# A change to a kernel

A Trainium2 kernel in raw Bass. Each change is traced through the code before it is run; then its result is given, and at the end why.

## The inputs

From the reference program:

~~~python
D_MODEL = 1024
BATCH = 1
SEQ = 1024
DEPTH = 1
D_POOL = D_MODEL
POOL_WINDOWS = (2, 4, 8, 16)
POOL_GROUPS = len(POOL_WINDOWS)
POOL_GROUP_WIDTH = D_POOL // POOL_GROUPS
D_SSM = D_MODEL
SSM_GROUP = 16
SSM_GROUPS = D_SSM // SSM_GROUP
SSM_STATE = 64
DT_MIN = 1e-3
DT_MAX = 1e-1
RMS_EPS = 1e-6
IN_SPLITS = (D_POOL, 2 * D_POOL, 2 * D_POOL + D_SSM, 2 * D_POOL + 2 * D_SSM,
             2 * D_POOL + 2 * D_SSM + D_MODEL)
IN_COLS = 2 * D_POOL + 2 * D_SSM + 2 * D_MODEL
kernel_name = 'hybrid_pool_s5_gated_block'
_drawn_inputs = setup_inputs
def setup_inputs(seed: int = 0) -> dict:
    key = jax.random.key(seed)
    ks = jax.random.split(key, 24)
    f32 = jnp.float32
    def nrm(k, shape, s):
        return jax.random.normal(k, shape, f32) * s
    G, P, H = SSM_GROUPS, SSM_STATE, SSM_GROUP
    n_idx = jnp.arange(P, dtype=f32)
    return {
        'x': nrm(ks[0], (BATCH, SEQ, D_MODEL), 1.0),
        'c': nrm(ks[1], (BATCH, D_MODEL), 1.0),
        'w_ada': nrm(ks[2], (DEPTH, D_MODEL, 3 * D_MODEL), 0.5 * D_MODEL ** -0.5),
        'b_ada': nrm(ks[3], (DEPTH, 3 * D_MODEL), 0.02),
        'norm_pre': 1.0 + nrm(ks[4], (DEPTH, D_MODEL), 0.02),
        'norm_post': 1.0 + nrm(ks[5], (DEPTH, D_MODEL), 0.02),
        'w_in': nrm(ks[6], (DEPTH, D_MODEL, IN_COLS), D_MODEL ** -0.5),
        'pool_w': nrm(ks[7], (DEPTH, POOL_GROUPS, POOL_GROUP_WIDTH, POOL_GROUP_WIDTH),
                      POOL_GROUP_WIDTH ** -0.5),
        'pool_scale': 1.0 + nrm(ks[8], (DEPTH, D_POOL), 0.02),
        'ssm_a_re': -0.5 + nrm(ks[9], (DEPTH, G, P), 0.01),
        'ssm_a_im': math.pi * n_idx + nrm(ks[10], (DEPTH, G, P), 0.01),
        'ssm_log_dt': jax.random.uniform(ks[11], (DEPTH, G), f32,
                                         math.log(DT_MIN), math.log(DT_MAX)),
        'ssm_b_re': nrm(ks[12], (DEPTH, G, P, H), (2 * H) ** -0.5),
        'ssm_b_im': nrm(ks[13], (DEPTH, G, P, H), (2 * H) ** -0.5),
        'ssm_c_re': nrm(ks[14], (DEPTH, G, H, P), P ** -0.5),
        'ssm_c_im': nrm(ks[15], (DEPTH, G, H, P), P ** -0.5),
        'ssm_d': nrm(ks[16], (DEPTH, G, H), 0.5),
        'glu_w': nrm(ks[17], (DEPTH, D_SSM, D_SSM), D_SSM ** -0.5),
        'glu_b': nrm(ks[18], (DEPTH, D_SSM), 0.02),
        'w_branch_pool': nrm(ks[19], (DEPTH, D_POOL, D_MODEL), D_POOL ** -0.5),
        'w_branch_ssm': nrm(ks[20], (DEPTH, D_SSM, D_MODEL), D_SSM ** -0.5),
        'w_out': nrm(ks[21], (DEPTH, D_MODEL, D_MODEL), D_MODEL ** -0.5),
    }
def setup_inputs(seed=0):
    import zlib
    import numpy as np
    out = dict(_drawn_inputs(seed))
    spreads = {}
    factors = {'norm_pre': 6.655,
     'norm_post': 22.46,
     'pool_scale': 25.821,
     'ssm_a_re': 64.0,
     'ssm_a_im': 43.256,
     'ssm_log_dt': 50.68,
     'ssm_b_re': 61.04,
     'ssm_b_im': 61.2,
     'ssm_c_re': 59.496,
     'ssm_c_im': 61.12,
     'glu_w': 6.216,
     'glu_b': 64.0}
    for name, (base, spread) in spreads.items():
        noise = np.random.default_rng([zlib.crc32(name.encode()), seed]).standard_normal(out[name].shape)
        drawn = base * np.exp(spread * noise) if base else spread * noise
        out[name] = __import__('jax').numpy.asarray(drawn.astype(out[name].dtype))
    for name, factor in factors.items():
        out[name] = (out[name] * factor).astype(out[name].dtype)
    return out
~~~

## The kernel

This version passes the check below. Parts that the changes do not touch are left out, as marked.

~~~python
from contextlib import ExitStack
import concourse.bass as bass
from concourse import mybir
from concourse.alu_op_type import AluOpType as ALU
ACT = mybir.ActivationFunctionType
F32 = mybir.dt.float32
F32R = mybir.dt.float32r
I32 = mybir.dt.int32
P = 128
D = 1024
KT = D // P
SEQ = 1024
CH = 8
NC = SEQ // CH
HALF = 512
G = 64
SG = 16
# ... lines 18 to 24 left out
TILE = 4096
# ... lines 26 to 50 left out
USE = {u: p for p, u in enumerate(USES)}
JOB = {u: j for j, u in enumerate(JOBS)}
# ... lines 53 to 55 left out
SPLIT = {u: s for s, u in enumerate([u for u in USES if u[0] != "ga"])}
P1, P2, P6, P5, P3, P4, P7 = range(7)
# ... lines 58 to 61 left out
S_POS = {u: n for n, u in enumerate(S_ORDER)}
W_ORDER = [(0, i) for i in range(7)]
# ... lines 64 to 73 left out
S_POS = {u: n for n, u in enumerate(S_ORDER)}
# ... lines 75 to 78 left out
W_POS = {u: n for n, u in enumerate(W_ORDER)}
OUT = range(NP + KT // 2, NP + KT)
OUT0, OUT_END = OUT[0], OUT[-1]
# ... lines 82 to 84 left out
S_ORDER += [(OUT_END, P3), (OUT_END, P4)]
S_POS = {u: n for n, u in enumerate(S_ORDER)}
# ... lines 87 to 90 left out
W_ORDER += [(OUT_END, P5), (OUT_END, P3), (OUT_END, P7), (OUT_END, P4)]
W_POS = {u: n for n, u in enumerate(W_ORDER)}
# ... lines 93 to 101 left out
for first_j, last_j in ((0, NP), (NP, OUT0), (OUT0, OUT_END + 1)):
# ... lines 103 to 108 left out
def side(j):
    return (j + (j < NP)) % 2
# ... lines 111 to 151 left out
def build(nc, x, c_d, cols_d, consts_d, a_re_d, a_im_d, log_dt_d, bc_d, w_ada_d, wstream_d, pool_d, w_out_d, out):
    ctx = ExitStack()
    with ctx:
# ... lines 155 to 159 left out
        def at(name, shape, offset, dt=F32):
            return nc.alloc_sbuf_tensor_at(name, shape, dt, offset=offset)
# ... lines 162 to 170 left out
        big = [P, KT, SEQ]
        b_shape = [P, 4, 2, 4, HALF]
        bop_at = cur[0]
        bop = new("bop", b_shape, F32R)
        ada = at("ada", b_shape, bop_at)
# ... lines 176 to 178 left out
        w_hi = [new(f"w_hi{s}", [P, KT, P], F32R) for s in range(2)]
        w_lo_at = cur[0]
        w_lo = [new(f"w_lo{s}", [P, KT, P], F32R) for s in range(2)]
        gt_at = cur[0]
        gt = [new(f"gt{s}", [P, SEQ]) for s in range(2)]
        mod_out = at("mod_out", [P, 2, D], gt_at)
        rt_at = cur[0]
        rt = [new(f"rt{s}", [P, SEQ]) for s in range(2)]
        diag = at("diag", [P, CH, P], rt_at)
        a_at = cur[0]
        b_at, c_at = a_at + 8 * TILE, a_at + 16 * TILE
        cur[0] = a_at + 24 * TILE
# ... lines 191 to 194 left out
        h_full = [at(f"h_full{k}", [P, SEQ], a_at + (2 * (k % 4) + k // 4) * TILE) for k in range(KT)]
# ... lines 196 to 199 left out
        wx_hi = at("wx_hi", [P, KT, P], c_at + 5 * TILE, F32R)
        wx_lo = at("wx_lo", [P, KT, P], rt_at + TILE, F32R)
        coef = at("coef", [P, G, CF], c_at)
        pair_raw = [at("pair_raw0", [P, 2, KT, P], c_at), at("pair_raw1", [P, 2, KT, P], raw_at)]
        pair_first = at("pair_first", [P, 2, KT, P], rt_at)
        glu_raw = at("glu_raw", [P, 2, KT, P], bop_at + 4 * TILE)
# ... lines 206 to 212 left out
        r_hi = [at("r_hi0", r_shape, c_at + 2 * TILE, F32R), at("r_hi1", r_shape, w_hi_at, F32R)]
        r_lo = [at("r_lo0", r_shape, c_at + 4 * TILE, F32R), at("r_lo1", r_shape, w_lo_at, F32R)]
        r_f = [at("r_f0", r_shape, c_at + 4 * TILE), at("r_f1", r_shape, w_lo_at)]
        glu_hi = at("glu_hi", r_shape, bop_at + 6 * TILE, F32R)
        glu_lo = at("glu_lo", r_shape, bop_at + 8 * TILE, F32R)
        glu_f = at("glu_f", r_shape, bop_at + 8 * TILE)
# ... lines 219 to 227 left out
        y_slot = at("y_slot", [P, 2, 2, 2, HALF], b_at + 4 * TILE)
        y_slot_lo = at("y_slot_lo", [P, 2, 2, 2, HALF], b_at + 4 * TILE, F32R)
        yt_f = at("yt_f", [P, 4, 2, 2, HALF], c_at)
        yt = at("yt", [P, 4, 2, 2, HALF], c_at, F32R)
        yt_hi = at("yt_hi", [P, 2, 2, 2, HALF], bop_at, F32R)
        yt_place = {1: 0, 0: 1, 3: 2, 2: 3}
        slot_place = {0: (0, 0), 2: (0, 1), 3: (1, 0), 1: (1, 1)}
        yz_new = [at(f"yz_new{n}", [P, SEQ], bop_at + (10 + n) * TILE) for n in range(6)]
        yz_new += [yz_new[1], yz_new[0]]
        ga_raw = at("ga_raw", [P, KT, KT * P], b_at)
        gx = [at("gx_low", [P, 4, 2, SEQ], a_at, F32R), at("gx_high", [P, 4, 2, SEQ], c_at, F32R)]
        def gated_part(q, k):
            return gx[k // 4][:, k % 4, q, :]
        m_f = at("m_f", big, bop_at)
        o_gated = at("o_gated", [P, D], bop_at)
        w_left = at("w_left", [P, 4, 2, 2, HALF], bop_at + 8 * TILE, F32R)
        w_slot = at("w_slot", [P, 4, 2, 2, HALF], b_at)
        w_slot_lo = at("w_slot_lo", [P, 4, 2, 2, HALF], b_at, F32R)
# ... lines 246 to 252 stand in the diff
        out_ring += [(raw_at + s * TILE, raw_at + s * TILE + half_tile) for s in range(2)]
        o_hi = [at(f"o_hi{s}", [P, HALF], hi, F32R) for s, (hi, lo) in enumerate(out_ring)]
        o_lo = [at(f"o_lo{s}", [P, HALF], lo, F32R) for s, (hi, lo) in enumerate(out_ring)]
        o_f = [at(f"o_f{s}", [P, HALF], lo) for s, (hi, lo) in enumerate(out_ring)]
        p1 = [0]
        def ssm(name, shape, dt=F32):
            t = at(name, shape, p1[0], dt)
            p1[0] += nbytes(shape)
            return t
        p1[0] = bop_at + 4 * TILE
        v = ssm("v", [P, GB, CH, SG])
        vt = ssm("vt", [P, GB, CH, SG])
# ... lines 265 to 268 left out
        assert p1[0] <= bop_at + 8 * TILE
        p1[0] = c_at + 6 * TILE
        bc = ssm("bc", [P, 5, GB, SG])
        cf = ssm("cf", [P, GB, IO])
        assert p1[0] <= c_at + 7 * TILE
        p1[0] = c_at + 7 * TILE
# ... lines 275 to 277 left out
        assert p1[0] <= c_at + 8 * TILE
        b12 = at("b12", [P, 4, HALF], bop_at + 6 * TILE)
        p1[0] = c_at
        win = ssm("win", [P, GB, P])
        u_in = [ssm("u_in0", [P, GB, NC])]
        pool_hi = ssm("pool_hi", [P, 2, SEQ], F32R)
        pool_lo = ssm("pool_lo", [P, 2, SEQ], F32R)
# ... lines 285 to 300 left out
        zp_t = [t[:, :] for t in (gt[1], rt[1], gt[0], rt[0])]
        zp_t += [t[:, :, :].rearrange("p g c -> p (g c)") for t in (cos_pa, sin_pa)]
        zp_t += [vta[:, :, :, :].rearrange("p g t h -> p (g t h)"), pu[:, :, :].rearrange("p t c -> p (t c)")[:, 0:SEQ]]
        zs_last = zp_t[6]
        pfix = ssm("pfix", [P, CH, 2])
        assert p1[0] <= c_at, p1[0]
# ... lines 307 to 314 left out
        stat = new("stat", [P, 6, 8])
# ... lines 316 to 319 left out
        y_tmp = at("y_tmp", [P, SEQ], cur[0])
# ... lines 321 to 330 left out
        ps = [psum("ps0"), psum("ps1"), psa]
        psb = psum("psb")
        def bank_of(j, i):
            even = side(j)
            if i in (P5, P3):
                return (ps[0] if even else ps[1])[:, HALF * even:HALF * even + HALF]
            if i == P2:
                return ps[1][:, HALF:D] if j else psb[:, 0:HALF]
            return ps[0][:, 0:HALF] if even else psb[:, HALF:D]
        turned = [(psa, HALF * (g // 3) + (P + SG) * (g % 3)) for g in range(6)] + [(psb, (P + SG) * g) for g in range(2)]
        xt = [ps[0], ps[1], psb, psa, psb, psa, psb, psb]
# ... lines 342 to 345 left out
        win_d = scratch("win_d", [KT, P, SEQ])
        wout_d = scratch("wout_d", [KT, P, SEQ])
        cos_d = scratch("cos_d", [KT // 2, P, SEQ])
        sin_d = scratch("sin_d", [KT // 2, P, SEQ])
        k_d = scratch("k_d", [KT, SG, GB, CH, SG])
        u_d = scratch("u_d", [KT, P, SEQ])
        y_d = scratch("y_d", [KT, P, SEQ])
        m1_d = scratch("m1_d", [KT, P, SEQ])
        gs_d = scratch("gs_d", [KT, P, SEQ])
        gp_d = scratch("gp_d", [KT, P, SEQ])
        zs_d = scratch("zs_d", [KT, P, SEQ])
        gate_d = scratch("gate_d", [D])
        zp_d = scratch("zp_d", [KT, P, SEQ])
        pair_d = {"us": u_d, "gp": gp_d, "zs": zs_d, "zp": zp_d}
        def two(name):
            return [sem(name + "0"), sem(name + "1")]
# ... lines 362 to 364 left out
        raw_in, raw_free = two("raw_in"), two("raw_free")
        hi_done, mm_done = sem("hi_done"), sem("mm_done")
        job_out = two("job_out") + [sem("job_out2")]
# ... lines 368 to 370 left out
        xt_done, h_hi_done = sem("xt_done"), sem("h_hi_done")
        x_sums, x_var, x_root, x_scaled = sem("x_sums"), sem("x_var"), sem("x_root"), sem("x_scaled")
        h_ready, h_done = sem("h_ready"), sem("h_done")
        b12_stored, b12_in, b12_hi, b12_lo = (sem("b12_stored"), sem("b12_in"), sem("b12_hi"),
                                              sem("b12_lo"))
        t_made, t_hi_done, t_done = sem("t_made"), sem("t_hi_done"), sem("t_done")
# ... lines 377 to 380 left out
        pair_in = two("pair_in")
        pair_sum, pair_hi, pair_lo = sem("pair_sum"), sem("pair_hi"), sem("pair_lo")
# ... lines 383 to 385 left out
        pair_stored = two("pair_stored")
# ... lines 387 to 392 left out
        win_in, wout_in, taps_in, tables_in, u_loaded = (sem("win_in"), sem("wout_in"), sem("taps_in"),
                                                         two("tables_in"), two("u_loaded"))
# ... lines 395 to 401 left out
        gs_stored = two("gs_stored")
        zs_stored = sem("zs_stored")
        y_loaded = [sem(f"y_loaded{w}") for w in range(4)]
        m1_stored = two("m1_stored")
        in_hi_done, in_lo_done = sem("in_hi_done"), sem("in_lo_done")
        gate_taken, gate_ready, gate_stored, row_in = (sem("gate_taken"), sem("gate_ready"),
                                                       sem("gate_stored"), sem("row_in"))
        reload_in = two("reload_in")
        zs_in, zp_in = two("zs_in"), sem("zp_in")
        gated, yz_done = sem("gated"), sem("yz_done")
        g_in = two("g_in")
        gx_low_read = sem("gx_low_read")
        m_sum, m_hi_done, m_lo_done = sem("m_sum"), sem("m_hi_done"), sem("m_lo_done")
        o_sums, o_var, o_root, o_ready = sem("o_sums"), sem("o_var"), sem("o_root"), sem("o_ready")
        o_part = sem("o_part")
        out_stored = two("out_stored")
        block = ctx.enter_context(nc.Block())
        def slot(u):
            return SLOT[JOB[u]]
        def evicted(u):
            return SLOT[:JOB[u] + 1].count(slot(u))
        x_view = x.rearrange("o (c t) d -> (o t) c d", t=CH)
        o_view = out.rearrange("o (c t) d -> (o t) c d", t=CH)
        def newton(steps, cols_, factor):
            tt, stt, ts = nc.vector.tensor_tensor, nc.vector.scalar_tensor_tensor, nc.vector.tensor_scalar
            var, root, r, t = stat[:, 1, cols_], stat[:, 2, cols_], stat[:, 3, cols_], stat[:, 4, cols_]
            steps.do(nc.vector.reciprocal(r, root))
            steps.do(tt(t, r, r, ALU.mult))
            steps.do(stt(t, t, -0.5, var, ALU.mult, ALU.mult))
            steps.do(stt(t, t, 1.5, r, ALU.add, ALU.mult))
            if factor != 1.0:
# ... lines 433 to 435 left out
        off = c_at + 6 * TILE
# ... lines 437 to 445 left out
        assert off <= c_at + 8 * TILE
        off = b_at + 3 * TILE
# ... lines 448 to 454 left out
        assert off <= b_at + 6 * TILE
        off = b_at + 6 * TILE
# ... lines 457 to 463 left out
        assert off <= b_at + 8 * TILE
# ... lines 465 to 483 left out
        def exp(steps, out_, in_, width):
            do = steps.do
            tt, stt, ts = nc.vector.tensor_tensor, nc.vector.scalar_tensor_tensor, nc.vector.tensor_scalar
# ... lines 487 to 489 left out
            do(stt(r, k, -0.693359375, q, ALU.mult, ALU.add))
            do(stt(r, k, 2.12194440054690583e-4, r, ALU.mult, ALU.add))
            c = [1.0, 1 / 2, 1 / 6, 1 / 24, 1 / 120, 1 / 720]
            do(ts(p, r, 1 / 5040, None, ALU.mult))
            for a in reversed(c):
                do(stt(p, p, a, r, ALU.add, ALU.mult))
# ... lines 496 to 498 left out
            do(stt(out_, in_, -87.0, p, ALU.is_ge, ALU.mult))
# ... lines 500 to 511 left out
        def reduced_angles(steps):
            do, stt = steps.do, nc.vector.scalar_tensor_tensor
            k, r, q = (wide[m] for m in ("k", "r", "q"))
            src = wide["ang"]
            for scale in (2048.0, 1.0):
                rounded(steps, k, src, 1.0 / (1.5707963267948966 * scale))
                for part in half_pi_parts():
                    do(stt(r, k, -part * scale, src, ALU.mult, ALU.add))
                    src = r
            rounded(steps, q, k, 0.25)
            do(stt(q, q, -4.0, k, ALU.mult, ALU.add))
        def sine(steps):
            do = steps.do
            tt, stt, ts = nc.vector.tensor_tensor, nc.vector.scalar_tensor_tensor, nc.vector.tensor_scalar
# ... lines 526 to 529 left out
            do(stt(p, p, 1 / 120, z, ALU.add, ALU.mult))
            do(stt(p, p, -1 / 6, z, ALU.add, ALU.mult))
            do(stt(wide["sn"], p, 1.0, r, ALU.add, ALU.mult))
        def cosine(steps):
            do = steps.do
            tt, stt, ts = nc.vector.tensor_tensor, nc.vector.scalar_tensor_tensor, nc.vector.tensor_scalar
# ... lines 536 to 538 left out
            do(stt(p, p, -1 / 720, z, ALU.add, ALU.mult))
            do(stt(p, p, 1 / 24, z, ALU.add, ALU.mult))
            do(stt(p, p, -0.5, z, ALU.add, ALU.mult))
            do(ts(wide["cs"], p, 1.0, None, ALU.add))
            do(stt(p, q, -1.0, q, ALU.mult, ALU.max))
# ... lines 544 to 617 left out
        def store_out(sp, t, n=0, part=slice(0, D)):
            sp.wait_ge(o_ready, OUT_ORDER.index(t) + 1 + n)
            done = (rt if t % 2 else gt)[side(OUT0 + t // 2)]
            sp.dma_start(o_view[t][:, part], done[:, part]).then_inc(out_stored[t % 2], 16)
        @block.sync
        def _(sp):
# ... lines 624 to 627 left out
            def pair_read(j):
                sp.wait_ge(pair_sum, 4 * j + 4)
                sp.wait_ge(pair_lo, W_POS[j, P4] + 1)
# ... lines 631 to 643 left out
            def store_gs(n):
                sp.wait_ge(job_out[slot(("gs", n))], evicted(("gs", n)))
                sp.dma_start(gs_d[n], gt[n % 2][:, :]).then_inc(gs_stored[n % 2], 16)
            sp.dma_start(cols[:, :], cols_d).then_inc(cols_in, 16)
            for t in range(CH):
                sp.dma_start(x_tok[:, t, :], x_view[t]).then_inc(tile_in[t], 16)
# ... lines 650 to 659 left out
            sp.wait_ge(h_done, KT)
            for k in range(4):
                sp.dma_start(b12_d[k], h_full[k][:, HALF:SEQ]).then_inc(b12_stored, 16)
# ... lines 663 to 709 left out
            def store_pair(j):
# ... lines 711 to 718 left out
                sp.dma_start(pair_d[kind][a], gt[side(j)][:, :]).then_inc(pair_stored[j % 2], 16)
                sp.dma_start(pair_d[kind][a + 1], rt[side(j)][:, :]).then_inc(pair_stored[j % 2], 16)
# ... lines 721 to 725 left out
            sp.wait_ge(job_out[slot(("zs", 0))], evicted(("zs", 0)))
            sp.dma_start(zs_d[0], gt[0][:, :]).then_inc(zs_stored, 16)
# ... lines 728 to 781 left out
            for m in range(KT):
                i, last = m // 2, m == KT - 1
                sp.wait_ge(x_done, m + 1)
                if not last:
                    load_win(m + 1)
                if m:
                    sp.wait_ge(taps_used, m)
                    if not last:
# ... lines 790 to 798 left out
                if m == 1:
                    sp.wait_ge(job_out[slot(("zs", 7))], evicted(("zs", 7)))
# ... lines 801 to 806 left out
                if m % 2 and not last:
# ... lines 808 to 813 left out
            def load_gp(n):
                sp.dma_start(gt[n % 2][:, :], gp_d[n]).then_inc(g_in[n % 2], 16)
# ... lines 816 to 828 left out
            sp.wait_ge(job_out[slot(("pp", 7))], evicted(("pp", 7)))
# ... lines 830 to 838 left out
            for n in range(KT - 1):
# ... lines 840 to 845 left out
                sp.wait_ge(job_out[slot(("bp", n))], evicted(("bp", n)))
# ... lines 847 to 861 left out
            sp.wait_ge(job_out[slot(("bp", 7))], evicted(("bp", 7)))
# ... lines 863 to 882 left out
            sp.dma_start(gt[0][:, :], y_d[6]).then_inc(zs_in[1], 16)
# ... lines 884 to 886 left out
            for n in range(2):
# ... lines 888 to 890 left out
                sp.dma_start(rt[n][:, :], m1_d[n]).then_inc(reload_in[n], 16)
                sp.dma_start(gt[n][:, :], gs_d[n]).then_inc(g_in[n], 16)
# ... lines 893 to 897 left out
            for n in range(KT):
# ... lines 899 to 902 left out
                        sp.dma_start(w_slot[:, k, e, :, :].rearrange("p f m -> p (f m)"),
                                     w_out_d[(k + 4 * e) * P:(k + 4 * e) * P + P, :]).then_inc(tile_in[k], 16)
                if n == 5:
                    sp.wait_ge(gate_ready, 1)
                    sp.dma_start(gate_d.rearrange("(k p) -> p k", p=P), gate_col[:, :], allow_slow_non_contiguous=True).then_inc(gate_stored, 16)
                if n == 6:
                    sp.wait_ge(gate_stored, 16)
                    sp.dma_start(gate_row[:, :], gate_d.unsqueeze(0).broadcast_to((P, D))).then_inc(row_in, 16)
                sp.wait_ge(m_sum, n + 1)
                if n + 2 < KT:
                    sp.dma_start(rt[n % 2][:, :], m1_d[n + 2]).then_inc(reload_in[n % 2], 16)
                    sp.dma_start(gt[n % 2][:, :], gs_d[n + 2]).then_inc(g_in[n % 2], 16)
# ... lines 915 to 929 stand in the diff
                sp.wait_ge(out_stored[s], 16 * (4 + s))
        @block.gpsimd
        def _(pool):
            steps = Steps(pool, pool_step)
            pool.wait_ge(angle_ready, 1)
            rotations(steps)
            pool.sem_inc(tabled, 1)
        @block.scalar
        def _(act):
            fn = nc.scalar.activation
            def split_hi(p):
                act.wait_ge(raw_in[p % 2], 16 * (p // 2) + 16)
# ... lines 942 to 945 left out
                fn((wx_hi if p == 2 else w_hi[p % 2])[:, :, :], raw[p % 2][:, :, :], ACT.Copy).then_inc(hi_done, 1)
# ... lines 947 to 950 left out
            fn(stat[:, 5, 0:1], cols[:, 0:1], ACT.Sqrt, scale=0.0)
            done = 0
            for half_, tiles in enumerate(X_TILES_ACT):
                for t in tiles:
# ... lines 955 to 957 left out
                    fn(gt[done % 2][:, :], x_tok[:, t, :], ACT.Square, accum_out=stat[:, 0, t:t + 1]).then_inc(x_sums, 1)
# ... lines 959 to 961 left out
                fn(stat[:, 2, cols4], stat[:, 1, cols4], ACT.Sqrt).then_inc(x_root, 1)
# ... lines 963 to 978 left out
            def h_high(k):
                act.wait_ge(h_ready, k + 1)
                fn(hb(0, k), halves(h_full[k][:, :]), ACT.Copy).then_inc(h_hi_done, 1)
# ... lines 982 to 998 left out
            act.wait_ge(h_done, KT)
            fn(eye_c[:, :, 0:P], ident.unsqueeze(1).broadcast_to((P, GB, P)), ACT.Copy).then_inc(eye_ready, 1)
            def evac(u, dst, func, **kw):
                act.wait_ge(mm_done, JOB[u] + 1)
                src = ps[slot(u)][:, :]
                if len(dst.shape) == 3:
                    src = src.rearrange("p (t c) -> p t c", c=NC)
                fn(dst, src, func, **kw).then_inc(job_out[slot(u)], 1)
# ... lines 1007 to 1010 left out
            for n in range(KT):
                if n >= 2:
                    act.wait_ge(gs_stored[n % 2], 16 * (n // 2))
                evac(("gs", n), gt[n % 2][:, :], ACT.Tanh, scale=0.5)
# ... lines 1015 to 1025 left out
            def pair_high(j, i):
                o = ring_slot(j, i)
                full, _, hi = ring_at(j, i)
# ... lines 1029 to 1055 left out
                fn(hi.rearrange("p (k m) -> p k m", m=P), src, ACT.Copy).then_inc(pair_hi, 1)
            def glu_results(j):
                if j >= OUT0 + 2:
                    for s in range(2):
                        act.wait_ge(out_stored[s], 16 * (j - OUT0 - 1))
                elif j >= OUT0:
                    act.wait_ge(m_sum, KT - 1 + j - OUT0)
                elif j < NP + 2:
                    act.wait_ge(job_out[slot(("bp", j - NP + 6))], evicted(("bp", j - NP + 6)))
                    act.wait_ge(m1_stored[side(j)], 16 * 4)
                else:
                    act.wait_ge(gated, 2 * (j - NP - 1))
            def copy_p1(j):
# ... lines 1069 to 1077 left out
                fn(gt[side(j)][:, 0:HALF], bank_of(j, P1), ACT.Copy).then_inc(p1_copied, 1)
            def copy_u2(j):
                act.wait_ge(st_done, S_POS[j, P6] + 1)
                fn(gt[side(j)][:, HALF:D], bank_of(j, P6), ACT.Copy).then_inc(u2_copied, 1)
            def copy_p5(j):
                if j == 0:
                    act.wait_ge(pair_lo, W_POS[0, P4] + 1)
                act.wait_ge(st_done, S_POS[j, P5] + 1)
                fn(rt[side(j)][:, HALF:D], bank_of(j, P5), ACT.Copy).then_inc(p5_copied, 1)
# ... lines 1087 to 1097 left out
            def c21(j):
                func, scale = pair_func(j)
                act.wait_ge(st_done, S_POS[j, P4] + 1)
                fn(rt[side(j)][:, 0:HALF], bank_of(j, P4), func, scale=scale, **pair_bias(j, 1)).then_inc(c21_done, 1)
            def func_c22(j):
                if in_place(j):
                    func, scale = pair_func(j)
                    act.wait_ge(c22_done, j + 1)
                    fn(rt[side(j)][:, HALF:D], rt[side(j)][:, HALF:D], func, scale=scale, **pair_bias(j, 1)).then_inc(func_done, 1)
            def func_c11_c12(j):
                if in_place(j):
# ... lines 1109 to 1111 left out
                    fn(gt[side(j)][:, :], gt[side(j)][:, :], func, scale=scale, **pair_bias(j, 0)).then_inc(func_done, 1)
# ... lines 1113 to 1131 left out
            evac(("zs", 0), gt[0][:, :], ACT.Silu)
# ... lines 1133 to 1196 left out
            def in_high(n):
                act.wait_ge(job_out[slot(("pp", n))], evicted(("pp", n)))
# ... lines 1199 to 1346 left out
            fn(stat[:, 5, 0:1], cols[:, 0:1], ACT.Sqrt, scale=0.0)
# ... lines 1348 to 1368 left out
            def squares(t, part, acc):
                done = (rt if t % 2 else gt)[side(OUT0 + t // 2)]
                fn(psa[:, part], done[:, part], ACT.Square, accum_out=stat[:, acc, t:t + 1]).then_inc(o_sums, 1)
            def root(t):
                act.wait_ge(o_var, OUT_ORDER.index(t) + 1)
                fn(stat[:, 2, t:t + 1], stat[:, 1, t:t + 1], ACT.Sqrt).then_inc(o_root, 1)
            act.wait_ge(gate_taken, KT)
            low_half, high_half = slice(0, HALF), slice(HALF, D)
            for j in OUT[1:]:
                more = j < OUT_END
# ... lines 1379 to 1404 left out
            def last_root(t, kept, new):
                act.wait_ge(o_part, t - CH + 3)
                fn(stat[:, 2, t:t + 1], stat[:, new, t:t + 1], ACT.Sqrt, scale=0.25 / D,
                   bias=stat[:, kept, t:t + 1]).then_inc(o_root, 1)
            t = CH - 2
            act.wait_ge(c11_done, OUT_END + 1)
            act.wait_ge(o_sums, t)
            squares(t, low_half, 0)
            act.wait_ge(c22_done, OUT_END + 1)
            squares(t + 1, high_half, 5)
            act.wait_ge(c12_done, OUT_END + 1)
# ... lines 1416 to 1418 left out
            act.wait_ge(st_done, S_POS[OUT_END, P4] + 1)
            fn(psa[:, low_half], bank_of(OUT_END, P4), ACT.Square, accum_out=stat[:, 0, t + 1:t + 2]).then_inc(o_sums, 1)
# ... lines 1421 to 1424 left out
        def _(dve):
            tt, stt = nc.vector.tensor_tensor, nc.vector.scalar_tensor_tensor
# ... lines 1427 to 1429 left out
            def split_lo(p):
                dve.wait_ge(hi_done, SPLIT[USES[p]] + 1)
                hi, lo = (wx_hi, wx_lo) if p == 2 else (w_hi[p % 2], w_lo[p % 2])
                tt(lo[:, :, :], raw[p % 2][:, :, :], hi[:, :, :].bitcast(F32), ALU.subtract).then_inc(raw_free[p % 2], 1)
            def row_sum(scratch_, row, acc):
                return stt(scratch_, row, 1.0, halves(silu_row[:, :]), ALU.mult, ALU.mult, accum_out=acc)
            def square_sum(t):
                dve.wait_ge(tile_in[t], 16)
                stt(rt[1][:, :], x_tok[:, t, :], 1.0, x_tok[:, t, :], ALU.mult, ALU.mult,
                    accum_out=stat[:, 0, t:t + 1]).then_inc(v_sums, 1)
            dve.wait_ge(par_in, 16 * 3)
            plain_angles(steps)
            for half_ in range(2):
# ... lines 1443 to 1449 left out
                ts(stat[:, 1, cols4], stat[:, 0, cols4], 1.0 / D, EPS, ALU.mult, ALU.add).then_inc(x_var, 1)
# ... lines 1451 to 1453 left out
                for t in range(4 * half_, 4 * half_ + 4):
                    ts(diag[:, t, :], ident, stat[:, 4, t:t + 1], None, ALU.mult).then_inc(x_scaled, 1)
# ... lines 1456 to 1462 left out
            def shift_sum(k):
# ... lines 1464 to 1466 left out
                stt(g_col[:, k:k + 1], mod_acc[:, KT + k:KT + k + 1], g_col[:, k:k + 1], npre[:, k:k + 1],
                    ALU.add, ALU.mult).then_inc(mod_ready, 1)
                tt(s_col[:, k:k + 1], mod_acc[:, k:k + 1], b_ada[:, k:k + 1], ALU.add).then_inc(mod_ready, 1)
            def split_h(k):
                dve.wait_ge(h_hi_done, k + 1)
                tt(hb(1, k), halves(h_full[k][:, :]), hb(0, k).bitcast(F32), ALU.subtract).then_inc(h_done, 1)
# ... lines 1473 to 1500 left out
            def t_sums(k):
                b11, b12 = h_full[k][:, 0:HALF], h_full[k][:, HALF:SEQ]
                b21, b22 = h_full[k + 4][:, 0:HALF], h_full[k + 4][:, HALF:SEQ]
# ... lines 1504 to 1510 left out
            def t_low(k):
                dve.wait_ge(t_hi_done, k + 1)
                tt(t_lo[:, k, :, :], t_f[:, k, :, :], t_hi[:, k, :, :].bitcast(F32), ALU.subtract).then_inc(t_done, 1)
            dve.wait_ge(mm_done, JOB[USES[2]] + 1)
            dve.wait_ge(coef_ready, 1)
            dve.wait_ge(h_done, KT)
# ... lines 1517 to 1521 left out
            t_low(0)
            t_sums(2)
            t_low(1)
# ... lines 1525 to 1625 left out
            def pair_low(j, i):
                dve.wait_ge(pair_hi, W_POS[j, i] + 1)
                full, lo, hi = ring_at(j, i)
                src = {P1: (0, 0), P2: (0, 4), P4: (1, 4)}.get(i)
                if src is not None:
                    full = quarter(j, *src)
                    lo, hi = block(j, lo), block(j, hi)
                tt(lo, full, hi.bitcast(F32), ALU.subtract).then_inc(pair_lo, 1)
            def c22(j):
                dve.wait_ge(st_done, S_POS[j, P7] + 1)
                dve.wait_ge(p5_copied, j + 1)
                tt(rt[side(j)][:, HALF:D], rt[side(j)][:, HALF:D], bank_of(j, P7), ALU.add).then_inc(c22_done, 1)
            def c11(j):
                dve.wait_ge(st_done, S_POS[j, P2] + 1)
                dve.wait_ge(p1_copied, j + 1)
                tt(gt[side(j)][:, 0:HALF], gt[side(j)][:, 0:HALF], bank_of(j, P2), ALU.add).then_inc(c11_done, 1)
            def c12(j):
                dve.wait_ge(st_done, S_POS[j, P3] + 1)
                dve.wait_ge(u2_copied, j + 1)
                tt(gt[side(j)][:, HALF:D], gt[side(j)][:, HALF:D], bank_of(j, P3), ALU.add).then_inc(c12_done, 1)
            pair_low(0, P1)
            pair_low(0, P2)
            dve.wait_ge(coef_stored, 16)
            t_low(2)
            t_low(3)
            sum1(0)
            sum2(0)
            sum4(0)
            for i in (P6, P5, P3, P4):
                pair_low(0, i)
            sum3(0)
            pair_low(0, P7)
            for j in range(NP):
                more = j + 1 < NP
                if j:
                    c22(j - 1)
                    pair_low(j, P5)
                    pair_low(j, P3)
                prepare(CHUNK_AT.get((j, "a")))
                c11(j)
                if more:
                    pair_low(j + 1, P1)
                    pair_low(j + 1, P2)
                if j:
# ... lines 1670 to 1722 left out
            def pooling(m, behind_first=None):
                i = m // 2
                dve.wait_ge(job_out[slot(("up", m))], evicted(("up", m)))
# ... lines 1726 to 1736 left out
                did(stt(o[:, :, 1:], s[:, :, 1:], 1.0 / WINDOWS[i], pu[:, :, 1:], ALU.mult, ALU.subtract))
# ... lines 1738 to 1745 left out
            def yp_out(n):
# ... lines 1747 to 1752 left out
                else:
                    dve.wait_ge(job_out[slot(("zp", n))], evicted(("zp", n)))
                stt(zp_t[n], ps[slot(("pp", n))][:, :], pscale[:, n:n + 1], zp_t[n],
                    ALU.mult, ALU.mult).then_inc(job_out[slot(("pp", n))], 1)
# ... lines 1757 to 1797 left out
            def m1_out(n):
# ... lines 1799 to 1802 left out
                stt(rt[n % 2][:, :], gt[n % 2][:, :], 1.0, ps[slot(("bp", n))][:, :], ALU.add, ALU.mult).then_inc(job_out[slot(("bp", n))], 1)
            def gate_sum(n):
# ... lines 1805 to 1807 left out
                did(stt(psa[:, :], ga_raw[:, n, :], 1.0, psb[:, :], ALU.mult, ALU.mult,
                        accum_out=mod_acc[:, n % 2:n % 2 + 1]))
                steps.landed()
                stt(gate_col[:, n:n + 1], mod_acc[:, n % 2:n % 2 + 1], b_ada[:, n + 16:n + 17],
# ... lines 1812 to 1818 left out
            def yz(n):
                e = GATED.index(n)
                y_tile = gt[0] if n == 6 else y_tmp
                dve.wait_ge(y_loaded[n // 2], 64)
                dve.wait_ge(zs_in[n == 6], 16 if n == 6 else 16 * e + 16)
                stt(yz_new[n][:, :], yz_new[n][:, :], 0.5, y_tile[:, :], ALU.mult, ALU.mult).then_inc(yz_done, 1)
# ... lines 1825 to 1840 left out
            def yt_low(k):
                dve.wait_ge(t_hi_done, 4 + k + 1)
                tt(yt[:, :, k, 1, :], yt_f[:, :, k, 1, :], yt[:, :, k, 0, :].bitcast(F32), ALU.subtract).then_inc(t_done, 1)
            def late_low(k, s):
                dve.wait_ge(t_hi_done, 6 + 2 * (1 - s) + k - 1)
                tt(y_slot_lo[:, k - 2, s, :, :], y_slot[:, k - 2, s, :, :], yt_hi[:, k - 2, s, :, :].bitcast(F32),
                   ALU.subtract).then_inc(t_done, 1)
# ... lines 1848 to 1863 left out
            def gate_of(n):
# ... lines 1865 to 1871 left out
                stt(yz_new[n][:, :], (rt if n % 2 else gt)[side(j)][:, :], 1.0, yz_new[n][:, :], ALU.add, ALU.mult).then_inc(gated, 1)
# ... lines 1873 to 1955 left out
            def merge(n):
# ... lines 1957 to 1959 left out
                stt(gt[q][:, :], gt[q][:, :], 1.0, ps[slot(("bs", n))][:, :], ALU.add, ALU.mult).then_inc(job_out[slot(("bs", n))], 1)
                dve.wait_ge(job_out[slot(("bs", n))], evicted(("bs", n)))
                dve.wait_ge(reload_in[q], 16 * (n // 2) + 16)
                tt(m_f[:, n, :], gt[q][:, :], rt[q][:, :], ALU.add).then_inc(m_sum, 1)
# ... lines 1964 to 1978 left out
            def wt_low(n, half_):
# ... lines 1980 to 1982 left out
                tt(w_slot_lo[:, k, e, f, :], w_slot[:, k, e, f, :], wt_hi[:, n, k, :].bitcast(F32), ALU.subtract).then_inc(t_done, 1)
# ... lines 1984 to 2000 left out
                    wt_low(1, 0)
                    wt_low(1, 1)
                    wt_low(0, 0)
                merge(n)
            def variance(t, early=None):
                one = slice(t, t + 1)
                if early is None:
                    ts(stat[:, 1, one], stat[:, 0, one], 0.25 / D, EPS, ALU.mult, ALU.add).then_inc(o_var, 1)
                else:
                    stt(stat[:, 1, one], stat[:, 5 - early, one], 0.25 / D, stat[:, early, one], ALU.mult, ALU.add).then_inc(o_var, 1)
            def tile_of(t):
                return (rt if t % 2 else gt)[side(OUT0 + t // 2)]
            def gate_out(t, part):
# ... lines 2014 to 2020 stand in the diff
            wt_low(0, 1)
            pair_low(j, P2)
            sum1(j)
            sum2(j)
            sum4(j)
            pair_low(j, P6)
            wt_low(2, 0)
            wt_low(2, 1)
            pair_low(j, P5)
            wt_low(3, 0)
            wt_low(3, 1)
            c11(j)
# ... lines 2033 to 2043 left out
            for j in OUT[1:]:
                more = j < OUT_END
# ... lines 2046 to 2075 left out
            j, t = OUT_END, CH - 2
            c22(j)
            dve.wait_ge(o_sums, t + 1)
            ts(stat[:, 0, t:t + 1], stat[:, 0, t:t + 1], 0.25 / D, EPS, ALU.mult, ALU.add).then_inc(o_part, 1)
            did(tt(o_gated[:, low_half], gt[side(j)][:, low_half], gate_row[:, low_half], ALU.mult))
            dve.wait_ge(o_sums, t + 2)
            ts(stat[:, 5, t + 1:t + 2], stat[:, 5, t + 1:t + 2], 0.25 / D, EPS, ALU.mult, ALU.add).then_inc(o_part, 1)
            gate_out(t + 1, high_half)
            c12(j)
            dve.wait_ge(c12_done, j + 1)
            did(tt(o_gated[:, high_half], gt[side(j)][:, high_half], gate_row[:, high_half], ALU.mult))
            dve.wait_ge(o_sums, t + 3)
            dve.wait_ge(o_part, 1)
            variance(t, 0)
# ... lines 2090 to 2096 stand in the diff
            did(tt(rt[side(j)][:, low_half], bank_of(j, P4), gate_row[:, low_half], ALU.mult))
            dve.wait_ge(o_root, t + 2)
            newton(steps, slice(t + 1, t + 2), 1.0)
            finish(t + 1, high_half)
            finish(t + 1, low_half)
        @block.tensor
        def _(pe):
            mm = nc.tensor.matmul
            h = tuple(lambda k, f, q=q: bop[:, 2 * (k // 4) + f, q, k % 4, :] for q in range(2))
            def k_step(u, k, x_hi, x_lo, order=range(KT)):
                p = USE[u]
                hi, lo = (wx_hi, wx_lo) if p == 2 else (w_hi[p % 2], w_lo[p % 2])
                for q, (a, b) in enumerate(((hi, x_hi), (hi, x_lo), (lo, x_hi))):
                    for f in range(2):
                        last = mm(ps[slot(u)][:, f * HALF:f * HALF + HALF], a[:, k, :], b(k, f),
                                  start=k == order[0] and q == 0, stop=k == order[-1] and q == 2)
                return last
            def begin(u):
                pe.wait_ge(raw_free[USE[u] % 2], USE[u] // 2 + 1)
                if evicted(u) > 1:
                    pe.wait_ge(job_out[slot(u)], evicted(u) - 1)
            def product(u, xs, split=None, between=None, low_read=None):
                begin(u)
                for k in range(KT):
# ... lines 2121 to 2124 left out
                    last = k_step(u, k, *xs)
                    if low_read is not None and k == 3:
                        last.then_inc(low_read, 1)
                last.then_inc(mm_done, 1)
            def transposed(k, tiles):
                if k >= 4:
                    pe.wait_ge(xt_taken, 5 if k == 7 else k - 3)
                for t in tiles:
                    if k == XT_ORDER[0]:
                        pe.wait_ge(x_scaled, t + 1)
                    last = mm(xt[k][:, t * P:t * P + P], x_tok[:, t, k * P:k * P + P], diag[:, t, :],
                              start=True, stop=True)
                if CH - 1 in tiles:
                    last.then_inc(xt_done, 1)
            def step(n, k):
                u = ("gs", n)
                if k == 0:
                    begin(u)
                    if n == 1:
                        pe.wait_ge(h_ready, 2)
                    elif n == 2:
                        pe.wait_ge(xt_taken, 4)
                pe.wait_ge(h_done, k + 1)
                last = k_step(u, k, *h)
                if k == KT - 1:
                    last.then_inc(mm_done, 1)
            for tiles in (range(0, 4), range(4, CH)):
                for k in XT_ORDER[:4]:
                    transposed(k, tiles)
            transposed(4, range(CH))
            step(0, 0)
            transposed(5, range(CH))
            step(1, 0)
            third = {2: (0, 1), 3: (2,), 5: (3,), 7: (4, 5, 6, 7)}
            for k in range(1, KT):
                if k + 5 < KT:
                    transposed(k + 5, range(CH))
                step(0, k)
                step(1, k)
# ... lines 2164 to 2167 left out
            def part_a(chunk):
# ... lines 2169 to 2176 left out
                for g in range(GB):
                    vg = v[:, g, :, :].rearrange("p j h -> p (j h)")
                    bank, at_ = turned[g]
                    last = mm(bank[:, at_:at_ + P + SG], vg, eye_c[:, g, :], start=True, stop=True)
                last.then_inc(a_done, 1)
            def half_product(j, i):
                _, w_low, w_high = ring_at(j, i)
                pe.wait_ge(pair_lo, W_POS[j, i] + 1)
# ... lines 2185 to 2210 left out
                        pe.wait_ge(c12_done, NP)
                    elif j >= 2:
                        pe.wait_ge(c12_done, j - 1)
                    else:
                        pe.wait_ge(job_out[j], SLOT[:len(FIRST)].count(j))
                elif i == P7:
                    pe.wait_ge(u2_copied, j + 1)
                elif i == P4:
                    pe.wait_ge(c22_done, j + 1)
                else:
                    pe.wait_ge(p5_copied, j + 1)
                bank = bank_of(j, i)
                adds = i in (P6, P7, P4, P3)
                wide_b = {P1: 0, P2: 2, P3: 3}.get(i)
                for k in range(4):
                    n = {P5: 0, P6: 1, P7: 2, P4: 3}.get(i)
                    if j >= OUT0 and n is None:
                        if i == P3:
                            pe.wait_ge(in_lo_done, 3 * KT + 5)
                        b_hi, b_lo = (w_22[:, k, q, :] if i == P3 else w_left[:, k, int(i == P2), q, :] for q in range(2))
                    elif j >= OUT0:
                        e, f = slot_place[n]
                        if j == OUT0:
                            pe.wait_ge(t_done, 10 + 2 * (1, 0, 2, 3).index(n) + k // 2 + 1)
                        b_hi, b_lo = wt_hi[:, n, k, :], w_slot_lo[:, k, e, f, :]
                    elif j >= NP and n is None:
                        b_hi, b_lo = (y_22[:, k, q, :] if i == P3 else y_left[:, k, int(i == P2), q, :] for q in range(2))
                    elif j >= NP and k < 2:
                        b_hi, b_lo = (yt[:, yt_place[n], k, q, :] for q in range(2))
                    elif j >= NP:
                        s, f = slot_place[n]
                        if j == NP:
                            pe.wait_ge(t_done, 6 + 2 * (1 - s) + k - 1)
                        b_hi, b_lo = yt_hi[:, k - 2, s, f, :], y_slot_lo[:, k - 2, s, f, :]
                    elif wide_b is None:
                        b_hi, b_lo = t_hi[:, k, n, :], t_lo[:, k, n, :]
                    else:
                        b_hi, b_lo = (bop[:, wide_b, q, k, :] for q in range(2))
                    w = slice(k * P, k * P + P)
                    a_hi, a_lo = w_high[:, w], w_low[:, w]
                    for q, (a, b) in enumerate(((a_hi, b_hi), (a_hi, b_lo), (a_lo, b_hi))):
                        last = mm(bank, a, b, start=k == 0 and q == 0 and not adds, stop=k == 3 and q == 2,
                                  skip_group_check=adds)
                last.then_inc(st_done, 1)
            for j in range(NP):
                half_product(j, P1)
                half_product(j, P2)
                if j == 0:
                    pe.wait_ge(t_done, 4)
                part_a(CHUNK_AT.get((j - 1, "b")))
                if j:
                    half_product(j - 1, P4)
                    half_product(j - 1, P3)
                part_a(CHUNK_AT.get((j, "a")))
                half_product(j, P6)
                half_product(j, P5)
                half_product(j, P7)
            turn0, order0 = ("up", 0), (4, 5, 6, 7, 0, 1, 2, 3)
            begin(turn0)
            pe.wait_ge(c21_done, NP - 1)
            pe.wait_ge(c12_done, NP - 1)
            for k in order0[:2]:
                k_step(turn0, k, *h, order0)
            half_product(NP - 1, P4)
            half_product(NP - 1, P3)
            for k in order0[2:]:
                if k == 0:
                    pe.wait_ge(b12_lo, 1)
                last = k_step(turn0, k, *h, order0)
            last.then_inc(mm_done, 1)
            def part_b(m):
# ... lines 2282 to 2284 left out
                for g in range(GB):
                    last = mm(psa[:, g * P:g * P + P], win[:, g, :], u_in[m % 2][:, g, :], start=True, stop=True)
                last.then_inc(x_done, 1)
            def part_taps(m):
# ... lines 2289 to 2292 left out
                for g in range(GB):
                    last = mm(psb[:, g * P:g * P + P], taps[:, g, :, :].rearrange("p r h -> p (r h)"), u_in[m % 2][:, g, :],
                              start=g % 4 == 0, stop=True, skip_group_check=True)
                last.then_inc(taps_used, 1)
            def part_states(m):
                pe.wait_ge(sq_ready, m + 1)
                pe.wait_ge(wout_in, 16 * m + 16)
                for g in range(GB):
                    last = mm(psb[:, g * P:g * P + P], wout[:, g, :, :].rearrange("p r h -> p (r h)"), sq[:, g, :],
                              start=False, stop=True, skip_group_check=True)
                last.then_inc(y_done, 1)
            def pool_product(n):
                u = ("pp", n)
                q = n % 2
                pe.wait_ge(job_out[slot(u)], evicted(u) - 1)
                for k in range(2):
                    for p, (a, b) in enumerate(((pw_hi, pool_hi), (pw_hi, pool_lo), (pw_lo, pool_hi))):
                        for f in range(2):
                            last = mm(ps[slot(u)][:, f * HALF:f * HALF + HALF], a[:, 2 * q + k, :],
                                      b[:, k, f * HALF:f * HALF + HALF],
                                      start=k == 0 and p == 0, stop=k == 1 and p == 2)
                last.then_inc(mm_done, 1)
# ... lines 2315 to 2345 left out
            pe.wait_ge(t_done, 6)
# ... lines 2347 to 2370 left out
def kernel(x, c, w_ada, b_ada, norm_pre, norm_post, w_in, pool_w, pool_scale,
# ... lines 2372 to 2405 left out
    for q, w in enumerate(WINDOWS):
# ... lines 2407 to 2430 left out
    args.append(nc.dram_tensor("out", (1, SEQ, D), F32, kind="ExternalOutput").ap())
# ... lines 2432 to 2434 left out
~~~

## The check

Each version is built for the chip and then run in the instruction-level simulator with its race detector on. The run must end, and the outputs must be finite and agree with the reference within bounds. A version can fail by a data race, a semaphore race, a deadlock, NaN or inf, wrong values, a read of memory that it has not written, or a refusal by the build. The simulator fills memory that was never written with NaN and refuses most reads of bytes that still belong to an earlier tile. The race detector takes semaphore waits and drains, with what follows from them, as order. Queue order serves between TensorE's matmuls and transposes, except in the row-tile case below; on another engine it does not order a compute instruction's write after an earlier compute instruction's read, whatever the distance. It also counts as data races, when nothing orders them, two engines on one PSUM bank and 32-partition quadrant, reads included; two matmuls from different row tiles of one tiling mode into one bank and quadrant; and two Pool instructions in which different Q7 cores both read or both write the same 16 partitions, the cores being counted from each operand's start partition. A wait on an engine's compute instruction covers its earlier compute instructions. Most reads of SBUF or PSUM bytes last written under another tensor's name are refused, padding included.

## Change 1, to the kernel above

~~~diff
--- before.py
+++ after.py
@@ -246,7 +246,7 @@
         wt_hi = at("wt_hi", [P, 4, 4, HALF], a_at, F32R)
         w_22f = at("w_22f", [P, 4, 2, HALF], c_at)
         w_22 = at("w_22", [P, 4, 2, HALF], c_at, F32R)
-        x_back = [at(f"x_back{s}", [P, SEQ], c_at + (6 + s) * TILE) for s in range(2)]
+        x_back = [at(f"x_back{t}", [P, SEQ], bop_at + (t - 5) * TILE if t >= CH - 2 else c_at + (6 + t % 2) * TILE) for t in range(CH)]
         half_tile = TILE // 2
         out_ring = [(w_hi_at + s * half_tile, w_lo_at + s * half_tile) for s in range(4)]
         out_ring += [(c_at + 4 * TILE + s * TILE, c_at + 4 * TILE + s * TILE + half_tile) for s in range(2)]
@@ -915,15 +915,19 @@
                 if n + 4 < KT:
                     load_w(USE["bs", n + 4])
             def load_x(t):
-                sp.dma_start(x_back[t % 2][:, :], x_view[t]).then_inc(reload_in[t % 2], 16)
+                sp.dma_start(x_back[t][:, :], x_view[t]).then_inc(reload_in[t % 2], 16)
             sp.wait_ge(mm_done, JOB["bs", 7] + 1)
             for k in range(4):
                 sp.dma_start(w_22f[:, k, 1, :], w_out_d[(k + 4) * P:(k + 4) * P + P, HALF:D]).then_inc(b12_in, 16)
             load_x(1)
             load_x(0)
             for t in OUT_ORDER[:-1]:
+                if t == CH - 3:
+                    sp.wait_ge(pair_lo, W_POS[OUT_END, P4] + 1)
+                    load_x(CH - 2)
+                    load_x(CH - 1)
                 store_out(sp, t)
-                if t + 2 < CH:
+                if t + 4 < CH:
                     load_x(t + 2)
             store_out(sp, CH - 1, 0, slice(HALF, D))
             for s in range(2):
@@ -2014,7 +2018,7 @@
                 did(tt(tile_of(t)[:, part], tile_of(t)[:, part], gate_row[:, part], ALU.mult))
             def finish(t, part):
                 dve.wait_ge(reload_in[t % 2], 16 * (5 + t // 2))
-                stt(tile_of(t)[:, part], tile_of(t)[:, part], stat[:, 4, t:t + 1], x_back[t % 2][:, part],
+                stt(tile_of(t)[:, part], tile_of(t)[:, part], stat[:, 4, t:t + 1], x_back[t][:, part],
                     ALU.mult, ALU.add).then_inc(o_ready, 1)
             whole, low_half, high_half = slice(0, D), slice(0, HALF), slice(HALF, D)
             j = OUT0
@@ -2090,7 +2094,7 @@
             dve.wait_ge(o_root, t + 1)
             newton(steps, slice(t, t + 1), 1.0)
             dve.wait_ge(reload_in[0], 16 * (5 + t // 2))
-            stt(gt[side(j)][:, :], o_gated[:, :], stat[:, 4, t:t + 1], x_back[0][:, :], ALU.mult, ALU.add).then_inc(o_ready, 1)
+            stt(gt[side(j)][:, :], o_gated[:, :], stat[:, 4, t:t + 1], x_back[t][:, :], ALU.mult, ALU.add).then_inc(o_ready, 1)
             dve.wait_ge(o_sums, t + 4)
             dve.wait_ge(o_part, 2)
             variance(t + 1, 5)
~~~

### Trace

1. The diff, hunk by hunk.
- Hunk 1: `x_back` grows from two tiles to eight names. Tiles 0 to 5 lie at `c_at + (6 + t % 2) * TILE`; tiles 6 and 7 lie at `bop_at + 1 * TILE` and `bop_at + 2 * TILE`.
- Hunk 2a: `load_x(t)` writes `x_back[t]`, still incrementing `reload_in[t % 2]` by 16.
- Hunk 2b: at `t == CH - 3` SP waits on `pair_lo` for `W_POS[OUT_END, P4] + 1`, then issues `load_x(6)` and `load_x(7)` ahead of `store_out(sp, 5)`. The in-loop reload runs only for `t + 4 < CH`.
- Hunk 3: `finish` reads `x_back[t]`.
- Hunk 4: the final `stt` for t = 6 reads `x_back[6]`.

2. Addresses and names. A `[P, SEQ]` fp32 tile takes 1024 × 4 = 4096 bytes per partition, equal to `TILE`. `x_back6` covers bytes 4096 to 8191 above `bop_at`, and `x_back7` covers 8192 to 12287. `o_gated` covers 0 to 4095, `w_left` starts at 8 tiles and `glu_raw` at 4 tiles, so none of these overlaps. `m_f` (`big`, 8 tiles from `bop_at`) does: `x_back6` is `m_f[:, 1, :]` and `x_back7` is `m_f[:, 2, :]`. No new space is taken. Each `x_back[t]` is written by `load_x(t)` under its own name; `x_back0/2/4` share one address and `x_back1/3/5` another, so a read must not fall after the next load. `load_x(t + 2)` follows `store_out(sp, t)`, which waits on `o_ready` for tile t, incremented by the `finish` that reads `x_back[t]`. That orders the shared-address reuse.

3. Are the readers of `m_f[:, 1:3, :]` finished when the loads land? `m_f` is the merged activation that feeds the OUT products; the lines that read it are left out. The new wait names `(OUT_END, P4)`, which the printed line `W_ORDER += [(OUT_END, P5), (OUT_END, P3), (OUT_END, P7), (OUT_END, P4)]` makes the last entry. `pair_low` waits on `pair_hi` for the same position and reads `quarter(j, *src)` itself, so this value covers every ScalarE `pair_high` and every earlier VectorE instruction, `merge` included. On the printed lines this overwrite is ordered.

4. Can the new `pair_lo` wait hang? It blocks SP before the store of tile 5 and whatever follows it. `glu_results(j)` for `j = OUT_END = OUT0 + 3` waits for `out_stored[s]` ≥ 16 × (3 − 1) = 32, which needs the stores of tiles 0 to 3 only. The definition of `OUT_ORDER` is left out; the tail (`o_root` t + 1 for t = 6, t + 2 for tile 7) puts 6 and 7 last. `pair_low(OUT_END, P4)` is not in the printed tail, so it precedes `c22(j)`. Its place against `finish(5, …)` does not matter, because `finish(5)` needs only `load_x(5)`, issued at t = 3. A cycle would need tile 5 to stand before tiles 0 to 3 in `OUT_ORDER`, which the pairing by `t // 2` makes unlikely.

5. Totals on `reload_in`. The merge phase brings each semaphore to 64: one load at n = 0, 1 and three more at `n + 2 < KT`, matching the wait `16 * (n // 2) + 16` = 64 at n = 6, 7. Then `reload_in[1]` gets x1, x3, x5, x7: 80, 96, 112, 128. `reload_in[0]` gets x0, x2, x4, x6: the same values. `finish` waits for `16 * (5 + t // 2)`: 80 at t = 0, 1; 96 at 2, 3; 112 at 4, 5; 128 at 6, 7. The in-loop condition fires for t = 0 to 3 (loads 2 to 5), and the new block supplies 6 and 7, so the totals agree and every wait is reachable.

6. Is the increment from `load_x(7)` ordered with the wait for 112 on `reload_in[1]`? Before the change, `load_x(7)` came after `store_out(sp, 5)`, whose `sp.wait_ge(o_ready, OUT_ORDER.index(5) + 1)` proved that `finish(5)` had passed `dve.wait_ge(reload_in[1], 112)`. Now it comes before that wait. What SP knows at the issue is the `o_ready` wait of the previous tile in `OUT_ORDER` and `pair_lo` of `(OUT_END, P4)`.
- The prologue loads `load_x(1)` before `load_x(0)`, which suggests the order 1, 0, 3, 2, with 4 and 5 next in one order or the other.
- Order …, 5, 4: at t = 5 SP has seen only `o_ready` for tiles up to 2 and 3. `load_x(5)` (to 112) and `load_x(7)` (to 128) share `reload_in[1]`, and `load_x(4)` and `load_x(6)` share `reload_in[0]`, with no SP wait on either semaphore. `load_x(4)` was issued one trip earlier.
- Order …, 4, 5: `finish(4)` is known done, so `reload_in[0]` is safe, while the wait of `finish(5)` is still not covered by `o_ready`.

7. Does the `pair_lo` wait cover it instead? It does only if `finish(4)` and `finish(5)` stand before `pair_low(OUT_END, P4)` on VectorE. Those lines (2046 to 2075) are left out. The printed structure speaks against it. Tiles 4 and 5 come from job `OUT0 + 2` and are finished inside the trip `j = OUT_END`, after a chain of squares, `variance`, `root` and `newton`. Weight splits run ahead of their products: the OUT0 prologue issues `pair_low(j, P2)`, `P6` and `P5` before `c11(j)`. The new block also sits ahead of `store_out(sp, 5)`; for `load_x(7)` it gains time over the old placement only if `pair_lo` reaches its last value before tile 5 is ready, that is before `finish(5)` has run.

8. What follows if it is not covered. The Trainium skill, "DMA: Bandwidth & Descriptors", states that two DMAs in flight on one semaphore let a wait pass on the later one's increments, that each engine posts its +1 independently, and that completion is not FIFO per issuing engine. With `reload_in[1]` at 96, sixteen increments drawn from x5 and x7 together would meet `wait_ge(reload_in[1], 112)`. SP has no wait on `reload_in[1]` showing that x5 landed before x7 was issued, and VectorE's wait is not ordered before x7's increments. Unless another wait shows that x5 landed first, this is a wait that different increments can meet. The read of `x_back[5]` would then also be unordered with its load, but as a consequence of the same wait.

9. Remaining places. The final reads of `x_back[6]` and `x_back[7]` wait for 128, the last value of each semaphore, so both loads have landed. The operands are fp32 SBUF on 128 partitions, as before, legal for VectorE and for a plain SP copy. `o_gated` writes stay below byte 4096 and miss `x_back6`. The `out_stored` counts are untouched.

10. Weighing. Addresses, names and totals hold, and the overwrite of `m_f` is closed by the `pair_lo` wait. The removed order is the one between the wait for 112 and the next load on the same semaphore; no printed line restores it, and only an unprinted VectorE placement of `finish(4)` and `finish(5)` before the last `pair_low` would. The semaphore race ranks first; a data race on `x_back5` or on `m_f` bytes ranks second; a hang is least likely. The forecast is a semaphore race on `reload_in`.

Verdict before the run: it fails with a semaphore race (chance of passing: 33 in 100).

### Result

The version failed with a semaphore race.

~~~text
SemaphoreRace: DVE (I-4695) waits for semaphore $227 reload_in0 >= 112, which can be met by SP (I-1020) (incremented it to 112) and also by SP (I-1022) (incremented it to 128): on hardware the wait may pass after either.
~~~

## Trying a fix

Step 6 found it, under its order 5, 4: the wait for 112 on `reload_in0` counts `load_x(4)`, and the hoisted `load_x(CH - 2)` supplies 128. `load_x(5)` and `load_x(CH - 1)` repeat the slip on `reload_in[1]`. Each hoisted load must follow the increments to 112.

~~~diff
--- before.py
+++ after.py
@@ -925,5 +925,7 @@
                 if t == CH - 3:
                     sp.wait_ge(pair_lo, W_POS[OUT_END, P4] + 1)
+                    sp.wait_ge(reload_in[0], 16 * 7)
                     load_x(CH - 2)
+                    sp.wait_ge(reload_in[1], 16 * 7)
                     load_x(CH - 1)
                 store_out(sp, t)
~~~

SP now issues tile 6 only after `reload_in[0]` holds 112, and tile 7 likewise on the other semaphore. An increment ordered after those that a `wait_ge` counted cannot race with it. Totals stay 128 and no semaphore is added. `load_x(4)` and `load_x(5)` are issued earlier and need nothing from the new waits, so a hang is unlikely. The left-out readers of `m_f` remain the main risk. Chance of passing: 88 in 100.

The patched version passed the check.

The run confirms that the added order cures the reported race; it was not on a chip. The wait on `reload_in[1]` was never tested alone. It gives up overlap: tile 6's load waits for tile 4's, and tile 5's store waits behind both. "must follow the increments to 112" is too strong: following VectorE's wait would also do. That `load_x(5)` and `load_x(CH - 1)` "repeat the slip" is not shown: the message names `reload_in0` alone, and whether `finish(5)` stands before the last `pair_low` is in left-out lines. That tiles 4 and 5 load earlier rested on the left-out `OUT_ORDER`; the patched run bears it out, since SP would otherwise have hung at the new waits.

## Why change 1 failed

What protected these lines before the change was the `o_ready` wait of `store_out(sp, t)`, passed before `load_x(t + 2)`. The deciding rule comes from the Trainium skill, "DMA: Bandwidth & Descriptors": with two DMAs in flight on one semaphore, the later one's early engine completions can fill the count while the earlier is unfinished. A chip could therefore read stale `x_back4` bytes, which still hold tile 2.

The trace in hindsight. Step 6 decided it, in its branch "Order …, 5, 4"; the last two counts of step 5 hold too. Step 8 followed only `reload_in[1]`, a possible fault that the message neither reports nor settles; the patched version orders that pair as well. Steps 3, 4, 6 and 7 rested on left-out lines. The failing run bears on steps 6 and 7: tile 5 likely precedes tile 4, and `pair_lo` does not cover `finish(4)`. The patched version keeps the `pair_lo` wait and the `bop_at` addresses and ran with no hang and no race on `m_f`, which bears out the conclusions of steps 3 and 4 for this check.

To carry over. When a load is moved ahead of the wait that used to precede it, check whether an earlier DMA on the same semaphore can still be in flight while its consumer's wait is still pending; correct totals do not close this, since increments from either DMA can meet the intermediate count.
